# A change to a kernel

A Trainium2 kernel in raw Bass. Each change is traced through the code before it is run; then its result is given, and at the end why.

## The inputs

From the reference program:

~~~python
D_MODEL = 1024
BATCH = 1
SEQ = 1024
DEPTH = 1
N_META = 16
SSM_WIDTH = D_MODEL // 2
SSM_GROUP = 16
SSM_GROUPS = SSM_WIDTH // SSM_GROUP
SSM_STATE = 64
MLSTM_WIDTH = D_MODEL // 2
MLSTM_HEADS = 4
MLSTM_HEAD_DIM = MLSTM_WIDTH // MLSTM_HEADS
MLSTM_CHUNK = 64
QK_CONV = 4
FFN_DIM = 2816
FFN_CONV = 3
NORM_EPS = 1e-6
PAD_LOG_INPUT_GATE = -1e4
IN_WIDTHS = (SSM_WIDTH, MLSTM_WIDTH, MLSTM_WIDTH, MLSTM_WIDTH, MLSTM_WIDTH, MLSTM_HEADS, MLSTM_HEADS, D_MODEL, D_MODEL)
IN_SPLITS = tuple(int(s) for s in np.cumsum(IN_WIDTHS)[:-1])
N_IN = int(sum(IN_WIDTHS))
HEAD_DIM = 64
D_MIX = D_MODEL
RWKV_WIDTH = D_MIX // 2
ATTN_WIDTH = D_MIX - RWKV_WIDTH
RWKV_HEADS = RWKV_WIDTH // HEAD_DIM
ATTN_HEADS = ATTN_WIDTH // HEAD_DIM
W_LORA = max(32, int(round(1.8 * RWKV_WIDTH ** 0.5 / 32)) * 32)
A_LORA = max(32, int(round(1.8 * RWKV_WIDTH ** 0.5 / 32)) * 32)
G_LORA = max(32, int(round(0.6 * RWKV_WIDTH ** 0.8 / 32)) * 32)
ATTN_COLS = 3 * ATTN_WIDTH
def setup_inputs(seed=0):
    out = dict(first_inputs(seed))
    for name, value in second_inputs(seed + 1).items():
        if name != "x":
            out[name + "_2"] = value
    return out
def setup_inputs(seed=0):
    import zlib
    import numpy as np
    out = dict(_drawn_inputs(seed))
    spreads = {}
    factors = {}
    for name, (base, spread) in spreads.items():
        noise = np.random.default_rng([zlib.crc32(name.encode()), seed]).standard_normal(out[name].shape)
        drawn = base * np.exp(spread * noise) if base else spread * noise
        out[name] = jnp.asarray(drawn.astype(out[name].dtype))
    for name, factor in factors.items():
        out[name] = (out[name] * factor).astype(out[name].dtype)
    return out
~~~

## The kernel

This version passes the check below. Parts that the changes do not touch are left out, as marked.

~~~python
from contextlib import ExitStack
import numpy as np
import concourse.bass as bass
from concourse import mybir
F = mybir.dt.float32
R = mybir.dt.float32r
ALU = mybir.AluOpType
ACT = mybir.ActivationFunctionType
AX_X = mybir.AxisListType.X
MUL, ADD, SUB, MAX, MIN = ALU.mult, ALU.add, ALU.subtract, ALU.max, ALU.min
T1 = 1040
CH1 = [(0, 264), (264, 264), (528, 512)]
T2 = 1024
CH2 = [(0, 512), (512, 512)]
CHN = [(14, 258), (272, 256), (528, 512)]
HALVES = (0, 1)
TT1 = [(128 * i, min(128, T1 - 128 * i)) for i in range(9)]
NB = 130
FQ = [(0, 6), (6, 6), (12, 5), (17, 5)]
MAGIC = 12582912.0
TWO_PI_HI = 6.28125
# ... lines 22 to 28 stand in the diff
    for name, n in (("g_mix_pre", 8), ("g_mix_post", 8), ("wqk", 32), ("bqk", 8), ("bgate", 1), ("g_head", 4),
                    ("ssm_d", 4), ("g_ffn_pre", 8), ("g_ffn_post", 8), ("fconv", 66), ("fcb", 22),
                    ("mix_norm", 8), ("smix", 14), ("w0", 4), ("a0", 4), ("k_k", 4), ("k_a", 4), ("r_k", 4),
                    ("ln_w", 4), ("ln_b", 4), ("attn_g", 4), ("ffn_norm", 8), ("fconv2", 66), ("fcb2", 22),
                    ("final", 8)):
        VCOLS[name] = (at, n)
        at += n
    return at
NV = _vec_layout()
END = "end of all"
class Signal:
    def __init__(self, sem):
        self.sem, self.n, self.at, self.total = sem, 0, {}, 0
    def value(self, event):
        if isinstance(event, int):
            return event
        if event == END:
            return self.total
        return self.at.get(event, 0) if self.total == 0 else self.at[event]
class Issued:
    def __init__(self, ins):
        self.ins = ins
    def then_inc(self, sig, event=None, by=1):
# ... lines 52 to 57 left out
class Lane:
# ... lines 59 to 75 left out
    def slots(self, n):
        for _ in range(n if self.fine else 0):
            self.due += self.fine
            while self.due >= 1:
                self.due -= 1
                self.step()
    def drain(self):
        while self.bg:
            self.step()
# ... lines 85 to 178 left out
def load_weight(D, K, i):
    if i < len(K.plan):
        _, src, kt = K.plan[i]
# ... lines 182 to 184 left out
        D.dma(K.raws[i % 2][:, 0:kt * 128], src).then_inc(K.raw[i % 2], ("in", i), by=16)
def split_act(A, K, i):
    if i < len(K.plan):
        kt = K.plan[i][2]
# ... lines 189 to 191 left out
        A.cp(K.his[i % 3][:, 0:kt * 128], K.raws[i % 2][:, 0:kt * 128]).then_inc(K.w.act, ("hi", i))
# ... lines 193 to 197 left out
            K.w.dve, ("lo", i))
def next_tile(L, K, ahead):
    i = L.tile
    L.tile += 1
    if i and ahead is not None:
        ahead(L, K, i + (4 if ahead is load_weight else 2))
    return i
def dense(P, K, S, name, m, kt, X, ready, chunks, ids=None):
    i = next_tile(P, K, None)
    assert K.plan[i][0] == name, (i, K.plan[i], name)
    shape = lambda t: t[:, 0:kt * 128].rearrange("p (k n) -> p k n", k=kt)
    wh, wl = shape(K.his[i % 3]), shape(K.los[i % 3])
    P.wait_ge(K.w.act, ("hi", i))
    P.wait_ge(K.w.dve, ("lo", i))
    for c, (c0, cn) in zip(ids or range(len(chunks)), chunks):
        b = K.fg.take(P, (name, m, c))
        op = None
        for k in range(kt):
            ready(k, c)
            x, y = X.hi(k, c0, cn), X.lo(k, c0, cn)
# ... lines 218 to 230 stand in the diff
    def __init__(self, tiles):
        self.t, self.n, self.read = tiles, {}, {}
    def take(self, L, user, writer):
        n = self.n.get(L, 0)
        self.n[L] = n + 1
        old = self.read.get((n - len(self.t)))
        if writer and old:
            for sig, event in old:
                L.wait_ge(sig, event)
        return n, self.t[n % len(self.t)]
    def done(self, n, *events):
        self.read[n] = events
def normalise_dve(V, K, S, H, rs, c, c0, cn, gname, tmp):
    for k in range(8):
        n, b = tmp.take(V, k, True)
        V.stt(b[:, 0:cn], H[:, k, c0:c0 + cn], K.vec(gname, k), rs[:, c0:c0 + cn], MUL, MUL).then_inc(S.dve, ("y", c, k))
        if k % 2 == 0:
            V.wait_ge(S.act, ("hi", c, k))
            V.tt(S.X.lo(k, c0, cn), b[:, 0:cn], S.X.hi(k, c0, cn).bitcast(F), SUB).then_inc(S.dve, ("lo", c, k))
            tmp.done(n, (S.dve, ("lo", c, k)))
# ... lines 251 to 268 left out
    for c, (c0, cn) in enumerate(chunks):
# ... lines 270 to 273 left out
    for c, (c0, cn) in enumerate(chunks):
# ... lines 275 to 288 left out
def pause(n):
    for _ in range(n):
        yield
def prenorm_pe(P, K):
# ... lines 293 to 295 left out
    for k in range(8):
        for c, (c0, cn) in enumerate(CH1):
# ... lines 298 to 300 left out
        P.step(K0)
def prenorm_act(A, K):
    S = K.pn
    for k in range(8):
        A.wait_ge(K.x[k], "x")
        for c, (c0, cn) in enumerate(CH1):
# ... lines 307 to 309 left out
        A.step(K0)
    A.table(LN_EXP)
    for c, (c0, cn) in enumerate(CH1):
# ... lines 313 to 315 left out
    for c, (c0, cn) in enumerate(CH1):
        normalise_act(A, K, S, c, c0, cn, K.tmp1)
def prenorm_dve(V, K):
    S = K.pn
    V.step(8 * K0)
    K.tmp1.n[V] = 24
    for c, (c0, cn) in enumerate(CH1):
# ... lines 323 to 325 left out
    for c, (c0, cn) in enumerate(CH1):
        normalise_dve(V, K, S, K.HB, K.rs0, c, c0, cn, "g_mix_pre", K.tmp1)
def prenorm_pool(G, K):
    K.tmp1.n[G] = 24
    for c, (c0, cn) in enumerate(CH1):
# ... lines 331 to 341 left out
    s.V = K.VX[:, 0:8 * NB].rearrange("p (r c) -> p r c", r=2)
# ... lines 343 to 412 left out
def ssm_pe(P, K):
# ... lines 414 to 419 left out
    yield from pause(PRE)
    for j in range(4):
# ... lines 422 to 445 left out
        yield from pause(MID)
# ... lines 447 to 460 left out
        yield from pause(POST)
def ssm_act(A, K):
# ... lines 463 to 470 left out
    yield from pause(PRE)
    for j in range(4):
# ... lines 473 to 482 left out
        yield from pause(MID - 1)
# ... lines 484 to 491 left out
        yield from pause(POST)
def ssm_dve(V, K):
# ... lines 494 to 583 left out
    yield from pause(PRE - 14)
    for j in range(4):
# ... lines 586 to 634 left out
        if j < 3:
# ... lines 636 to 638 left out
            yield from pause(MID - 18)
        else:
            yield from pause(MID - 4)
        yield from pause(8)
        yield from pause(POST)
# ... lines 644 to 660 left out
IN1 = ([("u", m) for m in range(4)] + [("v", m) for m in range(4)] + [("o", m) for m in range(4)]
       + [(n, h) for h in range(4) for n in ("q", "k")] + [("g", m) for m in range(NG)])
# ... lines 663 to 694 left out
        for c, (c0, cn) in enumerate(CH1):
# ... lines 696 to 737 left out
    for c, (c0, cn) in enumerate(CH1):
# ... lines 739 to 747 left out
    for sig in (K.in1.pe, K.in1.act, K.in1.dve, K.ssm.pe, K.ssm.act, K.ssm.dve, K.ssm.pool, K.pn.pool, *K.s1):
        L.wait_ge(sig, END)
def glu_pe(P, K):
    def ready(k, c):
        P.wait_ge(K.glu.act, ("hi", c, k))
        P.wait_ge(K.glu.dve if k % 2 == 0 else K.glu.pool, ("lo", c, k))
    for m in range(4):
        dense(P, K, K.glu, "glu", m, 4, K.G2, ready, CH1)
def glu_act(A, K):
    S = K.glu
    in1_over(A, K)
    splits_act(A, S, [K.HB[:, 4 + m, 0:T1] for m in range(4)], K.G2, CH1, ya_ready(A, K))
    for m in range(4):
        next_tile(A, K, split_act)
        for c, (c0, cn) in enumerate(CH1):
            n = 3 * m + c
            A.wait_ge(S.pe, ("glu", m, c))
            if n >= 2:
                A.wait_ge(S.dve, ("glu", n - 2))
            A.act(K.glus[n % 2][:, 0:cn], K.fg["glu", m, c][:, 0:cn], ACT.Sigmoid).then_inc(S.act, ("glu", n))
            K.fg.done(("glu", m, c), S.act, ("glu", n))
            A.tick()
def glu_dve(V, K):
    S = K.glu
# ... lines 772 to 774 left out
    for m in range(4):
        next_tile(V, K, split_dve)
        for c, (c0, cn) in enumerate(CH1):
            n = 3 * m + c
            V.wait_ge(S.act, ("glu", n))
            y = K.HB[:, 4 + m, c0:c0 + cn]
            V.tt(y, y, K.glus[n % 2][:, 0:cn], MUL).then_inc(S.dve, ("glu", n))
            V.tick()
def glu_pool(G, K):
    in1_over(G, K)
    splits_rest(G, K.glu, 1, K.glu.pool, [K.HB[:, 4 + m, 0:T1] for m in range(4)], K.G2, CH1, ya_ready(G, K))
def gate_views(K):
    g = Kernel()
    g.f, g.i = K.HB[32:36, 3, :], K.HB[0:4, 3, :]
    g.a, g.b, g.c = K.HB[32:36, 0, :], K.HB[32:36, 1, :], K.HB[32:36, 2, :]
    g.B, g.u, g.m = K.HB[0:4, 0, :], K.HB[0:4, 1, :], K.HB[0:4, 2, :]
    g.negM = K.HB[0:4, 3, :]
    return g
def mgates_pe(P, K):
    S, g = K.mg, gate_views(K)
# ... lines 795 to 801 stand in the diff
    for j, (t0, tn) in enumerate(TT1):
        P.tp(b[0:tn, 8 * j:8 * j + 4], g.u[:, t0:t0 + tn], K.ident[0:4, 0:4])
        op = P.tp(b[0:tn, 8 * j + 4:8 * j + 8], g.B[:, t0:t0 + tn], K.ident[0:4, 0:4])
    op.then_inc(S.pe, "turned")
def mgates_act(A, K):
    S, g = K.mg, gate_views(K)
    yield
    A.wait_ge(K.gt.dve, END)
    A.act(g.a, g.f, ACT.Abs).then_inc(S.act)
    A.after(S.act)
    A.act(g.a, g.a, ACT.Exp, scale=-1.0).then_inc(S.act)
    A.after(S.act)
    A.act(g.a, g.a, ACT.Ln, bias=K.one[32:36, :]).then_inc(S.act, "ln")
    yield
# ... lines 816 to 822 stand in the diff
    A.cp(K.UC[:, 0:8, :], v[:, 0:8, 0:4]).then_inc(S.act)
    A.cp(K.EC[:, 0:8, :], v[:, 0:8, 4:8]).then_inc(S.act)
    A.cp(K.UC[0:16, 8, :], v[0:16, 8, 0:4]).then_inc(S.act)
    A.cp(K.EC[0:16, 8, :], v[0:16, 8, 4:8]).then_inc(S.act, "UC")
    K.sb.done("gates", S.act, "UC")
def mgates_dve(V, K):
    S, g = K.mg, gate_views(K)
    d = S.dve
    yield
    V.wait_ge(S.act, "ln")
    V.stt(g.b, g.f, 0.0, g.a, MIN, SUB).then_inc(d)
    yield
    V.mset(g.c, 1.0).then_inc(d)
    V.after(d)
    V.scan(g.a, g.c, g.b, 0.0, MUL, ADD).then_inc(d)
    V.after(d)
    V.vcopy(g.B, g.a).then_inc(d)
    V.after(d)
    V.tt(g.u, g.i, g.B, SUB).then_inc(d)
    yield
    V.after(d)
    V.mset(g.negM, 0.0).then_inc(d)
    V.after(d)
    V.scan(g.m, g.negM, g.u, 0.0, ADD, MAX).then_inc(d)
# ... lines 847 to 853 stand in the diff
IN2 = [("g", m) for m in range(NG, 16)]
def in2_pe(P, K):
# ... lines 856 to 862 stand in the diff
    glu_over(A, K)
    for n, (name, m) in enumerate(IN2):
        next_tile(A, K, split_act)
        if n >= 2:
            A.wait_ge(K.s2[n % 2], ("out", n - 2))
        for c, (c0, cn) in enumerate(CH1):
            A.wait_ge(S.pe, (name, m, c))
            A.act(K.S2[n % 2][:, c0:c0 + cn], K.fg[name, m, c][:, 0:cn], ACT.Sigmoid).then_inc(S.act, (name, m, c))
            K.fg.done((name, m, c), S.act, (name, m, c))
            A.tick()
        A.after(S.act)
        A.dma(spill_place(K, name, m), K.S2[n % 2][:, 0:T1]).then_inc(K.s2[n % 2], ("out", n), by=16)
def in2_dve(V, K):
    glu_over(V, K)
    for name, m in IN2:
        next_tile(V, K, split_dve)
        for c in range(3):
            V.tick()
def in2_sp(D, K):
    for name, m in IN2:
# ... lines 883 to 885 left out
def mlstm_sp(D, K):
# ... lines 887 to 897 left out
    for h in range(4):
# ... lines 899 to 912 left out
        yield from pause(HN)
# ... lines 914 to 919 left out
def mlstm_pe(P, K):
    S = K.ml
    g = gate_views(K)
    for h in range(4):
        q, k, V = K.m_q[h % 2], K.m_k[h % 2], K.m_V
# ... lines 925 to 934 left out
        P.wait_ge(K.mg.dve, "negM")
        for c, (c0, cn) in enumerate(CH1):
# ... lines 937 to 939 left out
        for i, c0, cn in SCORE:
# ... lines 941 to 957 left out
        yield from pause(HN)
# ... lines 959 to 966 left out
def mlstm_act(A, K):
    S = K.ml
    for h in range(4):
# ... lines 970 to 984 left out
        for c, (c0, cn) in enumerate(CH1):
# ... lines 986 to 1008 left out
        yield from pause(HN // 2)
        A.wait_ge(S.dve, ("ms", h))
        A.act(K.m_small[:, 1, :], K.m_small[:, 1, :], ACT.Sqrt, bias=K.eps6, scale=1.0 / 128).then_inc(S.act, ("sd", h))
        yield from pause(HN - HN // 2)
        yield
        yield from pause(3)
def mlstm_dve(V, K):
    S = K.ml
    d = S.dve
    for h in range(4):
# ... lines 1019 to 1021 left out
        V.wait_ge(K.mg.act, "UC")
# ... lines 1023 to 1065 left out
        yield from pause(HN - 2)
# ... lines 1067 to 1092 left out
    for sig in (K.in2.pe, K.in2.act, K.ml.pe, K.ml.act, K.ml.dve, K.ml.pool, *K.s2):
# ... lines 1094 to 1106 left out
def merge_act(A, K):
# ... lines 1108 to 1110 left out
    for part, srcs, Y in (("a", ya, K.YA), ("b", yb, K.YB)):
        for c, (c0, cn) in enumerate(CHN):
            for k, src in enumerate(srcs):
                if part == "a":
                    A.wait_ge(K.glu.dve, END)
# ... lines 1116 to 1119 left out
        for c0, cn in WIDE:
# ... lines 1121 to 1127 left out
        for c, (c0, cn) in enumerate(CHN):
# ... lines 1129 to 1138 left out
        for c, (c0, cn) in enumerate(CHN):
# ... lines 1140 to 1144 left out
        for c, (c0, cn) in enumerate(CHN):
# ... lines 1146 to 1154 left out
        for c0, cn in WIDE:
# ... lines 1156 to 1175 left out
    for sig in (*K.s1, *K.s2):
# ... lines 1177 to 1186 left out
    for sig in (K.me.pe, K.me.act, K.me.dve, K.me.pool):
# ... lines 1188 to 1193 left out
        c0, cn = self.cols[c]
        return [(0, cn)] if cn <= 512 else [(0, 258), (258, cn - 258)]
    def h(self, m, c):
        c0, cn = self.cols[c]
        return self.H[:, m, c0:c0 + cn]
def squares_act(A, N, c, m, source):
    S, cn = N.S, N.cols[c][1]
    if m > 2:
        A.wait_ge(S.dve, ("acc", c, m - 2))
    for sig, event in source:
        A.wait_ge(sig, event)
    out = N.sq[(m - 1) % 2] if m else N.acc[c]
    A.act(out[:, 0:cn], N.h(m, c), ACT.Square).then_inc(S.act, ("sq", c, m))
def squares_dve(V, N, c, m):
    S, cn = N.S, N.cols[c][1]
    if m:
        V.wait_ge(S.act, ("sq", c, m))
        V.after(S.dve)
        V.tt(N.acc[c][:, 0:cn], N.acc[c][:, 0:cn], N.sq[(m - 1) % 2][:, 0:cn], ADD).then_inc(S.dve, ("acc", c, m))
def root_pe(P, K, N, c, name, last):
    P.wait_ge(N.S.dve, last)
    for n, (o, on) in enumerate(N.pieces(c)):
        b = K.sb.take(P, (N.S.name, name, c, n))
        P.mm(b[:, 0:on], K.ones, N.acc[c][:, o:o + on], True, True).then_inc(N.S.pe, (name, c))
def root_act(A, K, N, c, name):
    A.table(LN_EXP)
    for n, (o, on) in enumerate(N.pieces(c)):
        A.wait_ge(N.S.pe, (name, c))
        A.root(N.S.act, N.rs[:, o:o + on], K.sb[N.S.name, name, c, n][:, 0:on], K.eps6, 1.0 / 1024, ("root", name, c))
        K.sb.done((N.S.name, name, c, n), N.S.act, ("root", name, c))
# ... lines 1224 to 1263 stand in the diff
            V.after(d)
            V.tt(N.acc[c][:, 0:cn], N.acc[c][:, 0:cn], N.t[(m - 1) % 2][:, 0:cn], ADD).then_inc(d, ("acc2", c, m))
    for m in range(8):
        V.wait_ge(S.act, ("root", "sum", c))
# ... lines 1268 to 1279 stand in the diff
    d = S.dve
    def rest(k):
        if k % 2 == 0:
            V.wait_ge(S.act, ("hi", c, k))
            V.tt(N.X.lo(k, *N.cols[c]), N.t[k % 2][:, 0:cn], N.X.hi(k, *N.cols[c]).bitcast(F), SUB).then_inc(d, ("lo", c, k))
    for k in range(8):
        V.wait_ge(S.act, ("root", name, c))
        if k >= 2:
            V.wait_ge(d if k % 2 == 0 else S.pool, ("lo", c, k - 2))
# ... lines 1289 to 1295 stand in the diff
    for k in range(1, 8, 2):
        G.wait_ge(S.act, ("hi", c, k))
        G.tt(N.X.lo(k, *N.cols[c]), N.t[k % 2][:, 0:cn], N.X.hi(k, *N.cols[c]).bitcast(F), SUB).then_inc(
            S.pool, ("lo", c, k))
def joined_pool(G, K, N, c, res, come, out, stored, event):
    S = N.S
    for m in range(8):
        G.wait_ge(S.dve, ("g", c, m))
        G.wait_ge(K.hin[c][m], come)
        G.tt(N.h(m, c), N.h(m, c), res[m], ADD).then_inc(S.pool, ("h", c, m))
    normed_pool(G, N, c)
    for m in range(8):
        G.wait_ge(S.pool, ("h", c, m))
        G.dma(out(m, c), N.h(m, c)).then_inc(stored[m], event, by=16)
def half_pieces(c):
    return ([0, 1], CHN[0:2]) if c == 0 else ([2], CHN[2:3])
def out1_pe(P, K):
    S = K.n2
    def ready(k, c):
        P.wait_ge(K.me.act, ("X", k, 528 if c == 2 else 14))
        P.wait_ge(K.me.dve, ("X", k, 528 if c == 2 else 14))
    for c in HALVES:
        ids, cols = half_pieces(c)
        for m in range(8):
            dense(P, K, S, "wout", m, 8, K.X, ready, cols, ids)
        S.pe.at["wout", c] = S.pe.n
        P.bg.append(joined_pe(P, K, K.N2, c))
        P.fine = 1
def out1_act(A, K):
    S = K.n2
    me_over(A, K)
    for c in HALVES:
        ids, cols = half_pieces(c)
# ... lines 1329 to 1335 stand in the diff
            squares_act(A, K.N2, c, m, [(S.act, ("h", c, m))])
        A.bg.append(joined_act(A, K, K.N2, c, lambda L, c=c: L.wait_ge(S.pe, ("wout", c))))
        A.fine = 1
def out1_dve(V, K):
    S = K.n2
    me_over(V, K)
    for c in HALVES:
# ... lines 1343 to 1349 stand in the diff
def out1_pool(G, K):
    me_over(G, K)
    for c in HALVES:
        joined_pool(G, K, K.N2, c, K.n2x[c], ("n2", c), lambda m, c: K.h1[:, m, WIDE[c][0]:WIDE[c][0] + WIDE[c][1]], K.hs, "h1")
def out1_sp(D, K):
    me_over(D, K)
    for c, (c0, cn) in enumerate(WIDE):
        for m in range(8):
            D.dma(K.n2x[c][m], K.I["x1"][:, m, c0:c0 + cn]).then_inc(K.hin[c][m], ("n2", c), by=16)
    for m in range(16):
        next_tile(D, K, load_weight)
def ffn_items():
    for g, (f0, nf) in enumerate(FQ):
        if g == len(FQ) - 1:
            for c in HALVES:
                for i in range(f0, f0 + nf):
                    yield "gu", i, g, [c]
                for m in range(8):
                    yield "d", m, g, [c]
            continue
# ... lines 1370 to 1385 left out
def ffn_pe(P, K, f, ready):
    S = f.S
    for kind, i, g, cs in ffn_items():
        f0, nf = FQ[g]
        if kind == "gu":
            ids, cols = [], []
            for c in cs:
                ids, cols = ids + f.gate[c][0], cols + f.gate[c][1]
            dense(P, K, S, f.name + "g", i, 8, f.X, lambda k, n: ready(k, f.half[n]), cols, ids)
            dense(P, K, S, f.name + "u", i, 8, f.X, always, [f.cols[c] for c in cs], cs)
            continue
        for n, c in enumerate(cs):
# ... lines 1398 to 1405 left out
            for k in range(nf):
                P.wait_ge(S.dve, ("lo", f0 + k, c))
                x, y = f.PH[c][:, k, :], f.PL[c][:, k, :]
                P.mm(b[:, 0:512], wh[:, k, :], x, k == 0, False)
                P.mm(b[:, 0:512], wh[:, k, :], y, False, False)
                op = P.mm(b[:, 0:512], wl[:, k, :], x, False, k == nf - 1)
                if k < nf - 1:
                    P.slots(1)
            op.then_inc(S.pe, (f.name + "d", g, i, c))
            K.used[t] = (S.pe, (f.name + "d", g, i, c))
            S.pe.at["down", g, c] = S.pe.n
            P.slots(1)
        if g == LAST and i == 7:
            f.after_pe(P, cs[0])
def ffn_act(A, K, f, before):
    S = f.S
    before(A)
    for kind, i, g, cs in ffn_items():
        f0, nf = FQ[g]
        next_tile(A, K, split_act)
        if kind == "gu":
            k = i - f0
            for c in cs:
# ... lines 1429 to 1435 stand in the diff
                    ps = K.fg[f.name + "g", i, p]
                    A.wait_ge(S.pe, (f.name + "g", i, p))
                    A.cp(G[:, at:at + cn], ps[:, 0:cn]).then_inc(S.act, ("gate", i, c))
                    if c == 0 and p == f.gate[0][0][-1]:
                        A.cp(f.halo[:, i, :], ps[:, cn - 2:cn]).then_inc(S.act, ("halo", i))
                    K.fg.done((f.name + "g", i, p), S.act, ("gate", i, c) if c else ("halo", i))
                if f.start[c]:
                    if c:
                        A.wait_ge(S.act, ("halo", i))
                    A.cp(G[:, 0:2], f.halo[:, i, :] if c else K.zero2).then_inc(S.act, ("gate", i, c))
            for c in cs:
                C = f.C[TURN[i, c] % 4]
                A.wait_ge(S.dve, ("conv", i, c))
                A.act(C[:, :], C[:, :], f.kind).then_inc(S.act, ("bend", i, c))
            next_tile(A, K, split_act)
            for c in cs:
                A.slots(8)
                if g:
                    A.wait_ge(S.pe, ("down", g - 1, c))
                elif k == 0:
# ... lines 1456 to 1459 left out
        for c in cs:
            A.slots(nf)
            if g == 0 and f.copies:
                if i == 0:
                    for sig in K.hs:
                        A.wait_ge(sig, "h1")
                c0, cn = f.cols[c]
                A.wait_ge(S.pe, (f.name + "d", g, i, c))
                A.cp(K.HB[:, i, c0:c0 + cn], K.fg[f.name + "d", g, i, c][:, 0:cn]).then_inc(S.act, ("h", i, c))
                K.fg.done((f.name + "d", g, i, c), S.act, ("h", i, c))
        if g == LAST:
            squares_act(A, f.N, cs[0], i, [(S.dve, ("d", g, i, cs[0]))])
            if i == 7:
                f.after_act(A, cs[0])
def ffn_dve(V, K, f, before):
    S = f.S
    d = S.dve
    before(V)
    for kind, i, g, cs in ffn_items():
        f0, nf = FQ[g]
        next_tile(V, K, split_dve)
        if kind == "gu":
            k = i - f0
            w = lambda j: K.vec(f.vconv, 3 * i + j)
# ... lines 1484 to 1490 stand in the diff
                V.ts(C[:, :], G[:, 2:514], w(2), K.vec(f.vcb, i), MUL, ADD).then_inc(d)
                V.after(d)
                V.stt(C[:, :], G[:, 1:513], w(1), C[:, :], MUL, ADD).then_inc(d)
                V.after(d)
                V.stt(C[:, :], G[:, 0:512], w(0), C[:, :], MUL, ADD).then_inc(d, ("conv", i, c))
            next_tile(V, K, split_dve)
            for c in cs:
                C = f.C[TURN[i, c] % 4]
                V.slots(8)
                V.wait_ge(S.act, ("bend", i, c))
                V.wait_ge(S.pe, (f.name + "u", i, c))
                V.tt(C[:, :], C[:, :], K.fg[f.name + "u", i, c][:, 0:512], MUL).then_inc(d, ("up", i, c))
                K.fg.done((f.name + "u", i, c), d, ("up", i, c))
            for c in cs:
                C = f.C[TURN[i, c] % 4]
                V.wait_ge(S.act, ("hi", i, c))
                V.tt(f.PL[c][:, k, :], C[:, :], f.PH[c][:, k, :].bitcast(F), SUB).then_inc(d, ("lo", i, c))
            continue
        for c in cs:
            V.slots(nf)
# ... lines 1511 to 1531 left out
    for sig in (K.n2.pe, K.n2.act, K.n2.dve, K.n2.pool):
        L.wait_ge(sig, END)
def f1_over(L, K):
    for sig in (K.f1.pe, K.f1.act, K.f1.dve):
# ... lines 1536 to 1540 left out
    for sig in K.hs:
# ... lines 1542 to 1572 left out
    for sig in (K.n3.act, K.n3.dve, K.n3.pool, K.n3.pe):
        L.wait_ge(sig, END)
def in3_act(A, K):
# ... lines 1576 to 1579 left out
    for t in IN3:
        c, name, i = t
        next_tile(A, K, split_act)
        A.slots(8)
# ... lines 1584 to 1613 left out
def in3_dve(V, K):
# ... lines 1615 to 1617 left out
    for t in IN3:
        c, name, i = t
        next_tile(V, K, split_dve)
        V.slots(8)
# ... lines 1622 to 1694 left out
        for sig in (S.pe, S.act, S.dve, S.pool):
            if sig is not own:
                L.wait_ge(sig, ("end", u - 1))
def rwkv_pe(P, K, g):
    D, S = K.rw[g], K.rws[g]
    x = Half(D)
    for u, (j, hf) in enumerate(halves(g)):
# ... lines 1702 to 1710 left out
        yield from pause(Q1)
# ... lines 1712 to 1717 left out
        yield from pause(Q2)
# ... lines 1719 to 1742 left out
        yield from pause(Q3)
# ... lines 1744 to 1818 left out
        yield from pause(Q4)
# ... lines 1820 to 1822 left out
        yield from pause(1 + Q4)
# ... lines 1824 to 1827 left out
        yield from pause(1 + Q4)
# ... lines 1829 to 1832 left out
def rwkv_act(A, K, g):
# ... lines 1834 to 1836 left out
    for u, (j, hf) in enumerate(halves(g)):
# ... lines 1838 to 1845 left out
        yield from pause(Q1)
# ... lines 1847 to 1852 left out
        yield from pause(Q2)
# ... lines 1854 to 1860 left out
        A.act(x.lw, x.cum, ACT.Exp, scale=-1.0).then_inc(a, ("e3", u))
# ... lines 1862 to 1882 left out
        yield from pause(Q3)
# ... lines 1884 to 1906 left out
        yield from pause(Q4)
        yield from pause(1 + Q4)
# ... lines 1909 to 1912 left out
        yield from pause(1 + Q4)
        a.at["end", u] = a.n
def rwkv_dve(V, K, g):
# ... lines 1916 to 1920 left out
    for u, (j, hf) in enumerate(halves(g)):
# ... lines 1922 to 1930 left out
        yield from pause(Q1)
# ... lines 1932 to 1945 left out
        yield from pause(Q2)
# ... lines 1947 to 1973 left out
        yield from pause(Q3)
# ... lines 1975 to 2032 left out
        yield from pause(Q4)
# ... lines 2034 to 2038 left out
        yield from pause(1 + Q4)
# ... lines 2040 to 2047 left out
        yield from pause(1 + Q4)
# ... lines 2049 to 2053 left out
def rwkv_pool(G, K, g):
    D, S = K.rw[g], K.rws[g]
    x = Half(D)
    for u, (j, hf) in enumerate(halves(g)):
        half_over(G, S, u, S.pool)
        yield from pause(7 + Q1 + Q2)
# ... lines 2060 to 2076 left out
def attention_sp(D, K):
    S = K.at
    for j in range(4):
# ... lines 2080 to 2092 left out
        yield from pause(2 + Q5)
        yield
def attention_pe(P, K):
    S, ps = K.at, K.atb
    for j in range(4):
        yield
        V = K.aA[(18 * j) % 2]
# ... lines 2100 to 2137 left out
        yield from pause(2 + Q5)
# ... lines 2139 to 2145 left out
def attention_act(A, K):
    S, ps = K.at, K.atb
    a = S.act
    for j in range(4):
# ... lines 2150 to 2187 left out
        yield from pause(2 + Q5)
        yield
def attention_dve(V, K):
    S, ps = K.at, K.atb
    d = S.dve
    for j in range(4):
# ... lines 2194 to 2232 left out
        yield from pause(2 + Q5)
# ... lines 2234 to 2240 left out
    for sig in (K.in3.pe, K.in3.act, K.in3.dve, *K.pst):
        L.wait_ge(sig, END)
    for sig in K.hs:
        L.wait_ge(sig, ("h2", 1))
def braid(streams):
    late, step = streams[1], 0
    while streams:
        step += 1
        for s in list(streams):
            if s is late and step < LAG:
# ... lines 2251 to 2266 left out
def heads_pool(G, K):
    S = K.rl.pool
    in3_over(G, K)
    G.mset(K.reset[:, :], 1.0).then_inc(S)
    G.after(S)
    G.mset(by64(K.reset[:, :])[:, :, 0:1], 0.0).then_inc(S)
    G.after(S)
    G.mset(K.qz[64:128, 0, :], 0.0).then_inc(S)
    G.after(S)
    G.mset(K.qz[0:64, 1, :], 0.0).then_inc(S)
    streams = [rwkv_pool(G, K, 0), rwkv_pool(G, K, 1)]
    braid(streams)
def heads_sp(D, K):
    in3_over(D, K)
    D.dma(K.wl[:, :], K.I["lora_wa"]).then_inc(K.lora, by=16)
    D.dma(K.gl[:, :], K.I["lora_g"]).then_inc(K.lora, by=16)
    D.dma(K.amask[:, :], K.I["a_mask"]).then_inc(K.a_mask, by=16)
    braid([rwkv_sp(D, K, 0), rwkv_sp(D, K, 1), attention_sp(D, K)])
def heads_over(L, K):
    for S in (*K.rws, K.at):
# ... lines 2287 to 2309 stand in the diff
    heads_over(P, K)
    def ready(k, c):
        P.wait_ge(S.act, ("hi", c, k))
        P.wait_ge(S.dve if k % 2 == 0 else S.pool, ("lo", c, k))
    for c in HALVES:
        for m in range(8):
            dense(P, K, S, "wout2", m, 8, K.X2, ready, [CH2[c]], [c])
        S.pe.at["wout2", c] = S.pe.n
        P.bg.append(plain_pe(P, K, K.N5, c))
        P.fine = 1
def out2_act(A, K):
    S = K.n4
    heads_over(A, K)
    splits_act(A, S, [K.HB[:, m, 0:T2] for m in range(8)], K.X2, CH2, lambda k: None)
    for c in HALVES:
        for m in range(8):
            next_tile(A, K, split_act)
            A.slots(8)
            squares_act(A, K.N5, c, m, [(S.dve, ("h", c, m))])
        A.bg.append(plain_act(A, K, K.N5, c, lambda L, c=c: L.wait_ge(S.pe, ("wout2", c))))
        A.fine = 1
def out2_dve(V, K):
# ... lines 2332 to 2334 left out
    for c in HALVES:
        c0, cn = CH2[c]
        for m in range(8):
            next_tile(V, K, split_dve)
            V.slots(8)
            V.wait_ge(K.hin[c][m], ("n4", c))
            V.wait_ge(S.act, ("hi", c, m))
            V.wait_ge(S.dve if m % 2 == 0 else S.pool, ("lo", c, m))
            V.wait_ge(S.pe, ("wout2", m, c))
            V.tt(K.HB[:, m, c0:c0 + cn], K.n4x[c][m], K.fg["wout2", m, c][:, 0:cn], ADD).then_inc(S.dve, ("h", c, m))
            K.fg.done(("wout2", m, c), S.dve, ("h", c, m))
            squares_dve(V, K.N5, c, m)
        V.bg.append(plain_dve(V, K, K.N5, c, "ffn_norm", lambda L, c=c: L.wait_ge(S.pe, ("wout2", c))))
        V.fine = 1
def out2_pool(G, K):
    S = K.n4
    heads_over(G, K)
    splits_rest(G, S, 1, S.pool, [K.HB[:, m, 0:T2] for m in range(8)], K.X2, CH2, lambda k: None)
    for c in HALVES:
        normed_pool(G, K.N5, c)
def out2_sp(D, K):
    heads_over(D, K)
    for c, (c0, cn) in enumerate(CH2):
        for m in range(8):
            D.dma(K.n4x[c][m], K.h2[:, m, c0:c0 + cn]).then_inc(K.hin[c][m], ("n4", c), by=16)
# ... lines 2360 to 2377 stand in the diff
        yield
def last_sp(D, K):
    for c, (c0, cn) in enumerate(CH2):
        for m in range(8):
            D.wait_ge(K.n6.dve, ("out", c, m))
            D.dma(K.out[:, m, c0:c0 + cn], K.HB[:, m, c0:c0 + cn]).then_inc(K.outs, by=16)
    D.wait_ge(K.outs, END)
    for m in range(8):
        D.wait_ge(K.hs[m], END)
def make_signals(K):
    for name in ("pn", "in1", "ssm", "glu", "mg", "in2", "ml", "me", "n2", "f1", "n3", "in3", "rl", "at", "n4", "n5", "f2", "n6"):
        K.stages[name] = Stage(K, name)
    t = K.stages
    K.pn, K.in1, K.ssm, K.glu, K.mg, K.in2, K.ml = [t[n] for n in ("pn", "in1", "ssm", "glu", "mg", "in2", "ml")]
    K.me, K.n2, K.f1, K.n3, K.in3, K.rl = [t[n] for n in ("me", "n2", "f1", "n3", "in3", "rl")]
    K.at, K.n4, K.n5, K.f2, K.n6 = [t[n] for n in ("at", "n4", "n5", "f2", "n6")]
    K.rws = [Stage(K, f"rw{g}") for g in range(2)]
    K.w, K.gt, K.c = Kernel(), Kernel(), Kernel()
    K.w.act, K.w.dve = K.named("w_act"), K.named("w_dve")
    K.gt.pe, K.gt.dve = K.named("gt_pe"), K.named("gt_dve")
    K.c.cst, K.c.vec, K.c.pool, K.c.dve = [K.named("c_" + n) for n in ("cst", "vec", "pool", "dve")]
    several = lambda name, n: [K.named(f"{name}{i}") for i in range(n)]
    K.raw, K.x, K.hs = several("w_raw", 2), several("x_in", 8), several("h_out", 8)
    K.hin = [several("h_inA", 8), several("h_inB", 8)]
    K.s1, K.s2, K.m_ld, K.mgl = several("s1_out", 2), several("s2_out", 2), several("qk_in", 2), several("mg_in", 3)
    K.pst = several("p_out", 4)
    K.gpad, K.ssm_ld, K.m_v, K.rotl = [K.named(n) for n in ("gpad", "ssm_in", "vo_in", "rot_in")]
    K.lora, K.a_mask, K.a_ld, K.outs = [K.named(n) for n in ("lora_in", "mask_in", "a_in", "outs")]
def make_memory(K, nc, cx):
    I = K.I
    dram = lambda name, n, T: [nc.dram_tensor(f"{name}{i}", [128, T], F).ap() for i in range(n)]
    K.mq, K.mo, K.rkv, K.attn = dram("mq", 12, T1), dram("mo", 20, T1), dram("rkv", 12, T2), dram("attn", 12, T2)
    K.h1, K.h2 = [nc.dram_tensor(f"h{i}", [128, 8, T], F).ap() for i, T in ((1, T1), (2, T2))]
    ps = [cx.enter_context(nc.psum_tensor(f"ps{i}", [128, 512], F)) for i in range(8)]
    K.fg, K.sb, K.atb = Banks(ps[0:4]), Banks(ps[4:8]), Banks(ps[4:8])
    K.rw = [Kernel(), Kernel()]
    for g in range(2):
        K.rw[g].ps, K.rw[g].ld = Banks(ps[2 * g:2 * g + 2]), K.named(f"rw{g}_in")
    K.rings = [K.fg, K.sb, K.atb, K.rw[0].ps, K.rw[1].ps]
# ... lines 2417 to 2419 left out
    K.HB, vecs, cst, small = sb("HB", [128, 8, T1]), sb("vecs", [128, NV]), sb("cst", [128, 1224]), sb("small", [128, 8])
    K.vec = lambda name, i: vecs[:, VCOLS[name][0] + i:VCOLS[name][0] + i + 1]
    K.vecs, K.cst, K.small = vecs, cst, small
    K.ident, K.ones, K.ones64 = cst[:, 0:128], cst[:, 128:256], cst[:, 256:384]
    K.triu_neg, K.perm, K.mtri = cst[:, 384:512], cst[:, 512:640], cst[:, 640:768]
    K.levels = cst[:, 768:1216].rearrange("p (a x) -> p a x", x=64)
    K.mask64, K.mask16 = cst[:, 1216:1218], cst[:, 1218:1220]
    K.eps6, K.eps64, K.one, K.zero2 = small[:, 0:1], small[:, 1:2], small[:, 2:3], small[:, 4:6]
    K.raws = [sb(f"w_raw{i}", [128, 1024]) for i in range(2)]
    K.his = [sb(f"w_hi{i}", [128, 1024], R) for i in range(3)]
    K.los = [sb(f"w_lo{i}", [128, 1024], R) for i in range(3)]
# ... lines 2431 to 2433 left out
    K.X = Split([sb("XHA", [128, 8, 528], R), sb("XHB", [128, 8, 512], R)], [sb("XLA", [128, 8, 528], R), sb("XLB", [128, 8, 512], R)], 528)
    K.pn.X = K.X
    with ExitStack() as outer:
        ob = scope(outer)
        K.UC, K.EC = ob("UC", [128, 9, 4]), ob("EC", [128, 9, 4])
# ... lines 2439 to 2460 left out
    with ExitStack() as c4:
        sb = scope(c4)
        K.YA, K.YB = [Whole(*[sb(f"y{n}_{h}", [128, 4, T1], R) for h in "hl"]) for n in "ab"]
        K.mgt = tiles(sb, "mg", 3, 512)
# ... lines 2465 to 2485 left out
    f.gate, f.half, f.start = [([0, 1], CHN[0:2]), ([2], CHN[2:3])], {0: 0, 1: 0, 2: 1}, [0, 2]
    K.N2, K.N3 = norm(K.n2, f, 1, WIDE, K.X), norm(K.n3, f, 0, WIDE3, K.X)
    f.N = K.N3
    K.n2x = [residuals(f, 0, 514), residuals(f, 1, 512)]
    K.n3x = [residuals(f, 0, 512), [t[:, 0:512] for t in f.G + f.C]]
    place = lambda c, at, n: f.hf[1][:, at:at + n] if c == 0 else f.lf[1][:, at:at + n]
    K.pG, K.pS = [place(0, 0, 513), place(0, 513, 513)], [place(0, 1026 + 512 * i, 512) for i in range(3)] + [place(1, 0, 512)]
    K.prt, K.prot = place(1, 512, 512), place(1, 1024, 2048).rearrange("p (a t) -> p a t", a=2)
    K.halo3 = cst[:, 384:398]
# ... lines 2495 to 2498 left out
        K.ident2 = sb("ident2", [128, 64])
        K.WA2, K.GD2, K.wl, K.gl = sb("r_WA", [64, 1024]), sb("r_GD", [96, 1024]), sb("r_wl", [64, 512]), sb("r_gl", [96, 512])
        K.reset = sb("r_reset", [128, 512])
# ... lines 2502 to 2506 left out
        K.amask, K.amx, K.aden = sb("a_mask", [128, 1024]), sb("a_mx", [128, 16]), sb("a_den", [128, 16])
        K.qz, K.ak, K.aVT = sb("a_qz", [128, 2, 1024]), sb("a_k", [128, 1024]), sb("a_VT", [128, 1024])
        K.aA, K.aPT = tiles(sb, "a_A", 2, 1024), tiles(sb, "a_PT", 2, 1024)
    sb = scope(cx)
    K.X2 = Split([sb("X2HA", [128, 8, 512], R), sb("X2HB", [128, 8, 512], R)], [sb("X2LA", [128, 8, 512], R), sb("X2LB", [128, 8, 512], R)], 512)
    f = K.F2 = mixer(cx, "2")
    f.name, f.S, f.X, f.cols, f.kind, f.vconv, f.vcb, f.copies = "ffn2", K.f2, K.X2, CH2, ACT.Silu, "fconv2", "fcb2", False
    f.gate, f.half, f.start = [([0], CH2[0:1]), ([1], CH2[1:2])], {0: 0, 1: 1}, [2, 2]
    K.N5, K.N6 = norm(K.n5, f, 1, CH2, K.X2), norm(K.n6, f, 0, CH2, None)
# ... lines 2516 to 2547 left out
def sync_program(D, K):
# ... lines 2549 to 2557 left out
    D.rate = RM
    D.step()
    in2_sp(D, K)
    D.drain()
# ... lines 2562 to 2569 left out
def pool_program(G, K):
# ... lines 2571 to 2581 left out
    G.drain()
    glu_pool(G, K)
    mgates_pool(G, K)
    mlstm_pool(G, K)
    merge_pool(G, K)
    out1_pool(G, K)
    join1_pool(G, K)
    heads_pool(G, K)
    out2_pool(G, K)
def act_program(A, K):
    A.dma(K.cst[:, :], K.I["cst"]).then_inc(K.c.cst, by=16)
    A.dma(K.vecs[:, :], K.I["vecs"]).then_inc(K.c.vec, by=16)
    A.bg.append(ssm_act(A, K))
    A.step()
    for i in range(3):
        split_act(A, K, i)
    A.wait_ge(K.c.pool, END)
    A.wait_ge(K.c.vec, END)
    prenorm_act(A, K)
    A.hold, A.rate = False, RS
    in1_act(A, K)
    A.drain()
    gates_act(A, K)
# ... lines 2605 to 2611 stand in the diff
    A.drain()
    merge_act(A, K)
    out1_act(A, K)
    ffn_act(A, K, K.F1, lambda L: None)
    in3_act(A, K)
    A.drain()
    A.fine = 0
    heads_act(A, K)
    out2_act(A, K)
    ffn_act(A, K, K.F2, lambda L: None)
    A.drain()
def dve_program(V, K):
    V.bg.append(ssm_dve(V, K))
    V.step()
    for i in range(3):
        split_dve(V, K, i)
    V.wait_ge(K.c.cst, END)
    V.wait_ge(K.c.vec, END)
    prenorm_dve(V, K)
    V.hold, V.rate = False, RS
    in1_dve(V, K)
    V.drain()
    gates_dve(V, K)
# ... lines 2635 to 2641 stand in the diff
    V.bg.append(mlstm_dve(V, K))
    V.rate = RM
    in2_dve(V, K)
    V.drain()
    merge_dve(V, K)
    out1_dve(V, K)
    ffn_dve(V, K, K.F1, lambda L: None)
    in3_dve(V, K)
    V.drain()
    V.fine = 0
    heads_dve(V, K)
    out2_dve(V, K)
    ffn_dve(V, K, K.F2, lambda L: L.wait_ge(K.n4.dve, END))
    V.drain()
def pe_program(P, K):
    P.bg.append(ssm_pe(P, K))
    P.step()
    P.wait_ge(K.c.cst, END)
    prenorm_pe(P, K)
    P.hold, P.rate = False, RS
    in1_pe(P, K)
    P.drain()
    gates_pe(P, K)
# ... lines 2665 to 2671 stand in the diff
    in2_pe(P, K)
    P.drain()
    P.rate = 1
    merge_pe(P, K)
    out1_pe(P, K)
    ffn_pe(P, K, K.F1, normalised(P, K.n2))
    in3_pe(P, K)
    P.drain()
    P.fine = 0
    heads_pe(P, K)
    out2_pe(P, K)
    ffn_pe(P, K, K.F2, normalised(P, K.n5))
    P.drain()
def build(nc, I, out):
    with ExitStack() as cx:
        K = Kernel()
        K.I, K.out, K.all, K.stages, K.used, K.plan = I, out, [], {}, {}, list(weight_plan(I))
        def signal(name):
            K.all.append(Signal(cx.enter_context(nc.semaphore("s_" + name))))
            return K.all[-1]
# ... lines 2692 to 2718 left out
def weight_plan(I):
# ... lines 2720 to 2729 left out
    yield from gates[:NG]
    yield "gates", I["w_gates"][0], 8
    for m in range(4):
        yield "glu", I["w_glu"][m], 4
    yield from gates[NG:]
# ... lines 2735 to 2880 left out
~~~

## The check

Each version is built for the chip and then run in the instruction-level simulator with its race detector on. The run must end, and the outputs must be finite and agree with the reference within bounds. A version can fail by a data race, a semaphore race, a deadlock, NaN or inf, wrong values, a read of memory that it has not written, or a refusal by the build. The simulator fills memory that was never written with NaN and refuses most reads of bytes that still belong to an earlier tile.

## Change 1, to the kernel above

~~~diff
--- before.py
+++ after.py
@@ -22,7 +22,7 @@
 TWO_PI_LO = 0.0019353071795864769
 SC = float(128 ** -0.5)
 LN_EXP = 6
-LAG, K0, RS, RM, NG, PRE, MID, POST, HN, Q1, Q2, Q3, Q4, Q5 = 20, 1, 3, 4, 2, 18, 18, 8, 8, 1, 1, 1, 1, 1
+LAG, K0, RS, RM, NG, PRE, MID, POST, HN, Q1, Q2, Q3, Q4, Q5 = 20, 1, 3, 5, 4, 42, 18, 8, 8, 1, 1, 1, 1, 1
 VCOLS = {}
 def _vec_layout():
     at = 0
@@ -218,13 +218,15 @@
             P.mm(b[:, 0:cn], wh[:, k, :], x, k == 0, False)
             P.mm(b[:, 0:cn], wh[:, k, :], y, False, False)
             op = P.mm(b[:, 0:cn], wl[:, k, :], x, False, k == kt - 1)
-            if k < kt - 1:
+            if k < kt - 1 and turns_at(cn, k):
                 P.slots(1)
         op.then_inc(S.pe, (name, m, c))
         K.used[i] = (S.pe, (name, m, c))
         P.slots(1)
         if not P.fine:
             P.tick()
+def turns_at(cn, k):
+    return cn > 300 or k % 2
 def always(k, c):
     pass
 class Temps:
@@ -795,7 +797,7 @@
     yield
     yield
     yield
-    yield from pause(3)
+    yield from pause(10)
     b = K.sb.take(P, "gates")
     P.wait_ge(S.act, "exp")
     P.wait_ge(S.dve, "negM")
@@ -816,7 +818,7 @@
     yield
     A.wait_ge(S.dve, "Bm")
     A.act(g.B, g.B, ACT.Exp, scale=-1.0).then_inc(S.act, "exp")
-    yield from pause(3)
+    yield from pause(10)
     A.wait_ge(S.pe, "turned")
     A.wait_ge(S.pool, END)
     v = K.sb["gates"][:, 0:72].rearrange("p (a c) -> p a c", c=8)
@@ -847,7 +849,7 @@
     V.after(d)
     V.ts(g.negM, g.m, -1.0, None, MUL).then_inc(d, "negM")
     V.tt(g.B, g.B, g.m, ADD).then_inc(d, "Bm")
-    yield from pause(3)
+    yield from pause(10)
 def mgates_pool(G, K):
     G.mset(K.UC[:, 8, :], -1e30).then_inc(K.mg.pool)
     G.mset(K.EC[:, 8, :], 1.0).then_inc(K.mg.pool)
@@ -856,7 +858,7 @@
     for name, m in IN2:
         dense(P, K, K.in2, name, m, 8, K.X, always, CH1)
 def glu_over(L, K):
-    for sig in (K.glu.pe, K.glu.act, K.glu.dve, K.glu.pool, K.mg.pe, K.mg.act, K.mg.dve, K.mg.pool):
+    for sig in (K.glu.pe, K.glu.act, K.glu.dve, K.glu.pool):
         L.wait_ge(sig, END)
 def in2_act(A, K):
     S = K.in2
@@ -1224,40 +1226,37 @@
 def root_dve(V, N, c, name):
     V.wait_ge(N.S.act, ("root", name, c))
 def joined_pe(P, K, N, c):
-    yield from pause(4)
+    yield from pause(7)
     root_pe(P, K, N, c, "sum", ("acc", c, 7))
-    yield from pause(8)
-    yield from pause(8)
-    yield from pause(8)
+    yield from pause(37)
     root_pe(P, K, N, c, "sum2", ("acc2", c, 7))
-    yield from pause(16)
+    yield from pause(18)
 def joined_act(A, K, N, c, free):
     S, cn = N.S, N.cols[c][1]
-    yield from pause(7)
+    yield from pause(9)
     free(A)
     root_act(A, K, N, c, "sum")
-    yield from pause(5)
+    yield from pause(6)
     for m in range(8):
         if m > 2:
             A.wait_ge(S.dve, ("acc2", c, m - 2))
         A.wait_ge(S.pool, ("h", c, m))
         out = N.t[(m - 1) % 2] if m else N.acc[c]
         A.act(out[:, 0:cn], N.h(m, c), ACT.Square).then_inc(S.act, ("sq2", c, m))
-        yield
-    yield from pause(11)
+        yield from pause(3)
+    yield from pause(6)
     root_act(A, K, N, c, "sum2")
-    yield from pause(5)
+    yield from pause(3)
     for k in range(8):
         A.wait_ge(S.dve, ("y", c, k))
         A.cp(N.X.hi(k, *N.cols[c]), N.t[k % 2][:, 0:cn]).then_inc(S.act, ("hi", c, k))
-        yield
+        yield from pause(2)
 def joined_dve(V, K, N, c, gain, gnext, free):
     S, cn = N.S, N.cols[c][1]
     d = S.dve
-    yield from pause(8)
+    yield from pause(11)
     free(V)
     root_dve(V, N, c, "sum")
-    yield from pause(4)
     def add(m):
         if m:
             V.wait_ge(S.act, ("sq2", c, m))
@@ -1268,12 +1267,13 @@
         V.stt(N.h(m, c), N.h(m, c), K.vec(gain, m), N.rs[:, 0:cn], MUL, MUL).then_inc(d, ("g", c, m))
         if m >= 2:
             add(m - 2)
-        yield
+        yield from pause(3)
+    yield
     add(6)
+    yield from pause(3)
     add(7)
-    yield from pause(12)
+    yield from pause(7)
     root_dve(V, N, c, "sum2")
-    yield from pause(4)
     yield from normed_dve(V, K, N, c, gnext, "sum2")
 def normed_dve(V, K, N, c, gnext, name):
     S, cn = N.S, N.cols[c][1]
@@ -1289,7 +1289,7 @@
         V.stt(N.t[k % 2][:, 0:cn], N.h(k, c), K.vec(gnext, k), N.rs[:, 0:cn], MUL, MUL).then_inc(d, ("y", c, k))
         if k:
             rest(k - 1)
-        yield
+        yield from pause(2)
     rest(7)
 def normed_pool(G, N, c):
     S, cn = N.S, N.cols[c][1]
@@ -1329,7 +1329,7 @@
         for m in range(8):
             next_tile(A, K, split_act)
             for n, (c0, cn) in zip(ids, cols):
-                A.slots(8)
+                A.slots(8 // len(ids))
                 A.wait_ge(S.pe, ("wout", m, n))
                 A.cp(K.HB[:, m, c0:c0 + cn], K.fg["wout", m, n][:, 0:cn]).then_inc(S.act, ("h", c, m))
                 K.fg.done(("wout", m, n), S.act, ("h", c, m))
@@ -1343,7 +1343,7 @@
         ids, cols = half_pieces(c)
         for m in range(8):
             next_tile(V, K, split_dve)
-            V.slots(8 * len(ids))
+            V.slots(8)
             squares_dve(V, K.N2, c, m)
         V.bg.append(joined_dve(V, K, K.N2, c, "g_mix_post", "g_ffn_pre", lambda L, c=c: L.wait_ge(S.pe, ("wout", c))))
         V.fine = 1
@@ -1429,7 +1429,7 @@
                 n = TURN[i, c]
                 G = f.G[n % 4]
                 for p, (c0, cn) in zip(*f.gate[c]):
-                    A.slots(8)
+                    A.slots(8 // len(f.gate[c][0]))
                     if n >= 4:
                         A.wait_ge(S.dve, ("conv", *AT_TURN[n - 4]))
                     at = f.start[c] + c0 - f.gate[c][1][0][0]
@@ -1484,7 +1484,7 @@
             for c in cs:
                 n = TURN[i, c]
                 G, C = f.G[n % 4], f.C[n % 4]
-                V.slots(8 * len(f.gate[c][0]))
+                V.slots(8)
                 V.wait_ge(S.act, ("gate", i, c))
                 if n >= 4:
                     V.wait_ge(d, ("lo", *AT_TURN[n - 4]))
@@ -2287,23 +2287,22 @@
         for sig in (S.pe, S.act, S.dve, S.pool):
             L.wait_ge(sig, END)
 def plain_pe(P, K, N, c):
-    yield from pause(4)
+    yield from pause(7)
     root_pe(P, K, N, c, "sum", ("acc", c, 7))
-    yield from pause(13)
+    yield from pause(21)
 def plain_act(A, K, N, c, free):
-    yield from pause(7)
+    yield from pause(9)
     free(A)
     root_act(A, K, N, c, "sum")
-    yield from pause(2)
+    yield from pause(3)
     for k in range(8):
         A.wait_ge(N.S.dve, ("y", c, k))
         A.cp(N.X.hi(k, *N.cols[c]), N.t[k % 2][:, 0:512]).then_inc(N.S.act, ("hi", c, k))
-        yield
+        yield from pause(2)
 def plain_dve(V, K, N, c, gain, free):
-    yield from pause(8)
+    yield from pause(11)
     free(V)
     root_dve(V, N, c, "sum")
-    yield
     yield from normed_dve(V, K, N, c, gain, "sum")
 def out2_pe(P, K):
     S = K.n4
@@ -2360,18 +2359,17 @@
     for m in range(16):
         next_tile(D, K, load_weight)
 def final_pe(P, K, N, c):
-    yield from pause(4)
+    yield from pause(7)
     root_pe(P, K, N, c, "sum", ("acc", c, 7))
-    yield from pause(13)
+    yield from pause(21)
 def final_act(A, K, N, c):
-    yield from pause(7)
+    yield from pause(9)
     A.wait_ge(K.f2.pe, ("down", LAST, 0))
     root_act(A, K, N, c, "sum")
     yield from pause(10)
 def final_dve(V, K, N, c):
-    yield from pause(8)
+    yield from pause(11)
     root_dve(V, N, c, "sum")
-    yield
     for m in range(8):
         V.wait_ge(N.S.act, ("root", "sum", c))
         V.stt(N.h(m, c), N.h(m, c), K.vec("final", m), N.rs[:, 0:512], MUL, MUL).then_inc(N.S.dve, ("out", c, m))
@@ -2605,7 +2603,6 @@
     A.bg.append(mgates_act(A, K))
     A.rate = 1
     glu_act(A, K)
-    A.drain()
     A.bg.append(mlstm_act(A, K))
     A.rate = RM
     in2_act(A, K)
@@ -2635,7 +2632,6 @@
     V.bg.append(mgates_dve(V, K))
     V.rate = 1
     glu_dve(V, K)
-    V.drain()
     glu_over(V, K)
     V.vcopy(K.sel4[:, :, :], K.cst[0:4, 1220:1224].unsqueeze(2).broadcast_to([4, 4, 128])).then_inc(K.c.dve, "sel4")
     V.wait_ge(K.c.dve, "sel4")
@@ -2665,7 +2661,6 @@
     P.bg.append(mgates_pe(P, K))
     P.rate = 1
     glu_pe(P, K)
-    P.drain()
     P.wait_ge(K.c.dve, "sel4")
     P.bg.append(mlstm_pe(P, K))
     P.rate = RM
~~~

### Trace

1. The hunks, in order.
   - Constants: RM 4→5, NG 2→4, PRE 18→42.
   - `dense`: slots are thinned by `turns_at`.
   - `mgates_pe/act/dve`: the tail goes from `pause(3)` to `pause(10)`. This touches bank "gates", UC and EC.
   - `glu_over`: drops the four `K.mg` signals.
   - `joined_*`, `normed_dve`, `plain_*`, `final_*`: new pause counts. These touch N.t, N.rs and N.acc.
   - `out1_act/dve` and `ffn_act/dve`: new slot counts.
   - The three programs lose the `drain()` between glu and the mlstm append.

2. NG=4. `IN1` takes `range(NG)`, `IN2` takes `range(NG, 16)`, and `weight_plan` yields `gates[:NG]` then `gates[NG:]`. IN1 has 4+4+4+8+4 = 24 tiles and IN2 has 12. The order of names agrees with `assert K.plan[i][0] == name`. `K.mo` has 20 tensors, for 4 "o" and 16 "g". The split stays consistent.

3. PRE=42. `pause(PRE)` on PE and ACT is 42 yields, and DVE has `pause(PRE - 14)` = 28, so all three grow by 24. MID is still 18 and `MID - 18` is 0. The ssm streams start later by the same amount, and `drain()` after in1 still finishes them. The ssm bodies are left out, so the fixed 14-step difference cannot be recounted. Equal shifts keep their relative order.

4. mgates steps. PE has three yields plus 10, so the transposes are in step 14. ACT has one yield, then Abs/Exp/Ln in step 2, two more yields, and Exp of B in step 4; the bank read is in step 14. DVE waits for "ln" in step 2, scans in step 3, and issues "negM" and "Bm" in step 4. glu gives 4×3 = 12 ticks at rate 1. After glu, all of DVE's mgates work is issued, while PE's transposes and ACT's copies fall in step 14, inside in2.

5. Does the sel4 handshake deadlock? PE runs `P.wait_ge(K.c.dve, "sel4")` before in2, so before its transposes. DVE issues sel4 after `glu_over`. Had `glu_over` still waited for `K.mg.pe` END, DVE would wait for PE and PE for DVE. That list now holds only glu signals. glu.act completes in ACT's twelve ticks, whose mgates part waits only for "Bm" (DVE step 4). Pool's glu work waits for in1 and glu sources. The cycle is absent.

6. What did the dropped mg waits protect?
   - mlstm_pe has `P.wait_ge(K.mg.dve, "negM")`.
   - mlstm_dve has `V.wait_ge(K.mg.act, "UC")`.
   - ACT's bank read waits for "turned" and for `S.pool` END, which covers the memsets of UC and EC.
   - The bank is released by `K.sb.done("gates", S.act, "UC")`.
   - in2_act writes K.S2, and mgates names, besides the constants `K.ident` and `K.one`, only HB rows 0–3, UC, EC and the bank.
   - An ACT read of UC inside mlstm_act would need some other order behind the copies, since the previous one was `glu_over` in in2_act. Lines 970–984 are left out, so this stays open and is not counted as a fault.

7. Does mlstm overtake mgates on one lane? Both sit in `bg`. `Lane.step` is left out. If the front stream is stepped first, PE, ACT and DVE all use two steps for the rest of mgates before mlstm, so their alignment is equal. SP has no such prefix and is two steps ahead, with RM=5 and three ticks per tile (15 steps per tile). SP loads weights four tiles ahead (`i + 4`), so two steps do not starve PE.

8. `turns_at` count. With kt=8 and cn ≤ 300, slots come at k=1,3,5 plus the final one: 4. With cn=512 there are 7+1 = 8.
   - out1 half 0 has widths 258 and 256, so 4+4 = 8 on PE. ACT has `8 // 2` twice and DVE has `V.slots(8)`.
   - Half 1 gives 8 on all three.
   - ffn1's gate has 4+4 for c=0 and 8 for c=1; ACT matches and DVE has 8 each. Up products are 512 wide and give 8.
   - ffn2's gate gives 8, and ACT has `8 // 1`.
   - Down is untouched at nf per half. The lanes stay equal.

9. joined steps, counted from 1.
   - PE: root sum at 8, root sum2 at 8+37 = 45, end at 63.
   - ACT: root at 10, square m at 16+3m (last 37), root sum2 at 37+3+6 = 46, copy k at 49+2k (last 63), end at 65.
   - DVE: scale m at 12+3m (last 33), add(6) at 37, add(7) at 40, sum2 at 47, y k at 47+2k, and rest(k−1) at 47+2k.

10. Dependencies. add(m−2) at 12+3m needs the square at 10+3m. Square m at 16+3m needs acc2 m−2 from 12+3m. PE at 45 needs acc2 7 from 40. ACT at 46 needs PE's 45, and DVE at 47 needs ACT's 46. Copy k at 49+2k needs y k from 47+2k. rest(k−1) at 47+2k needs copy k−1, also at 47+2k. That last pair is level, but ACT's copy needs only the y of two steps before, so it does not close a loop.

11. ACT needs 65 steps while half 1 gives 8×8 = 64. The second ACT stream may therefore lag by one. Then DVE at odd step s waits for ACT at s+1. A deadlock would need ACT to meet a foreground wait on DVE exactly between them, such as `("conv", i, c)`. Those waits stand at multiples of 8 in ffn's first group. The DVE steps with this wait are 49, 51, …, 63, all odd, so no boundary lies between s and s+1. The other waits have at least one step of margin and remain satisfied.

12. Is half 1 normalised before PE needs it? The last group visibly runs c=0 fully first. Group 0's order (lines 1370–1385) is left out. Six gate/up pairs on c=0 would give 6×16 = 96 slots against 65. This count is the one that shrank (24→16 per pair) while the stream grew from about 45, so it cannot be fully closed here. In the last group, c=1 gives 5×16+8×5 = 120 slots, enough for N3's first half.

13. Shared temporaries. N.rs is rewritten by ACT in half 1 only after ACT waited for `("y", 0, 7)`, the last DVE read. N.t[0] is rewritten by square 1 after Pool's `("h", 1, 1)`, which follows DVE's "g", issued after rest(7) of half 0, and Pool's own lo 7. The stretched pauses remove no wait.

14. plain and final. PE root at 8, ACT at 10, DVE at 12. y k is at 12+2k, copy k at 13+2k, and rest(k−1) at 12+2k against a copy at 11+2k. The last step is 29, within 64. In final, DVE's `("root", ...)` at 12 follows ACT's 10. Nothing is inverted.

15. Weighing. The arithmetic of pauses and slots balances on all lanes, and the dropped mg waits match the removed drains. The riskiest new access is the mlstm read of UC and EC while mgates finishes inside in2; `V.wait_ge(K.mg.act, "UC")` closes it on DVE. The open places are ACT's own UC read, the queue order in `Lane.step`, and group 0's item order. A race or a deadlock there is possible but not shown, and the forecast is a pass.

Verdict before the run: it passes the check (chance of passing: 73 in 100).

### Result

The version passed the check.

## Why change 1 passed

A near version deadlocked:

~~~text
DeadlockException: Deadlock detected!
simulate(): machine quiescent with 15 timeline(s) still parked — deadlock:
  Core 0: ACT waits for DVE, DVE waits for ACT.
  Core 0: ACT is stuck at I-5317 (Activation, kernel.py:115): s_n5_dve (Sem162) is 13 and must be >= 15. DVE I-10836 (TensorTensor, kernel.py:117) would add 1, but comes 1 instruction after I-10835, where DVE is stuck; 24 mo
~~~

From that version to this one:

~~~diff
--- before.py
+++ after.py
@@ -2288,21 +2288,20 @@
             L.wait_ge(sig, END)
 def plain_pe(P, K, N, c):
-    yield from pause(4)
+    yield from pause(7)
     root_pe(P, K, N, c, "sum", ("acc", c, 7))
-    yield from pause(13)
+    yield from pause(21)
 def plain_act(A, K, N, c, free):
-    yield from pause(7)
+    yield from pause(9)
     free(A)
     root_act(A, K, N, c, "sum")
-    yield from pause(2)
+    yield from pause(3)
     for k in range(8):
         A.wait_ge(N.S.dve, ("y", c, k))
         A.cp(N.X.hi(k, *N.cols[c]), N.t[k % 2][:, 0:512]).then_inc(N.S.act, ("hi", c, k))
-        yield
+        yield from pause(2)
 def plain_dve(V, K, N, c, gain, free):
-    yield from pause(8)
+    yield from pause(11)
     free(V)
     root_dve(V, N, c, "sum")
-    yield
     yield from normed_dve(V, K, N, c, gain, "sum")
 def out2_pe(P, K):
@@ -2361,16 +2360,15 @@
         next_tile(D, K, load_weight)
 def final_pe(P, K, N, c):
-    yield from pause(4)
+    yield from pause(7)
     root_pe(P, K, N, c, "sum", ("acc", c, 7))
-    yield from pause(13)
+    yield from pause(21)
 def final_act(A, K, N, c):
-    yield from pause(7)
+    yield from pause(9)
     A.wait_ge(K.f2.pe, ("down", LAST, 0))
     root_act(A, K, N, c, "sum")
     yield from pause(10)
 def final_dve(V, K, N, c):
-    yield from pause(8)
+    yield from pause(11)
     root_dve(V, N, c, "sum")
-    yield
     for m in range(8):
         V.wait_ge(N.S.act, ("root", "sum", c))
~~~

The easiest place to break was the pairing of `plain_act` with `normed_dve`, which now spends two steps per `k`. The deciding rule comes from the code: a wait must not precede, in slot order, foreground work that its partner needs before it reaches the awaited instruction.

In the near version ACT's copies were at step 10+k (`pause(7)`, `pause(2)`, one `yield` each). DVE's `y` k was at 10+2k. Half 1's foreground resumes every 8 slots.

By step 16 DVE has counted seven `acc`, y0 to y3, lo0 and lo2, which is 13, the message's value. Next comes half 1's `("acc", 1, 1)`, number 14, and only at step 18 y4, number 15. ACT's copy 4, at step 14, waits for 15. DVE's add waits for `("sq", 1, 1)`, which ACT issues only after step 16. That closes the cycle. The value 15 fits copy 4; the match of I-5317 and I-10836 to copy and add is likely, since the message prints no event names.

In this version `pause(9)`, `pause(3)` and `yield from pause(2)` put copy k at 13+2k. `pause(11)` puts `y` k at 12+2k. Each copy follows its `y` by one step, and `rest(k - 1)` at 12+2k follows copy k−1 at 11+2k. No wait points forward.

On a chip. No chip run of this version is shown, and a pass in the simulator leaves that open.

The trace in hindsight. The forecast was right. Step 14 decided it: its 12+2k, 13+2k and 11+2k recount correctly, and the near run shows what happens when that spacing is missing.

Step 5 is false in "waits only for "Bm"": within the twelve ticks `mgates_act` also has `A.wait_ge(K.gt.dve, END)`. The conclusion about the sel4 cycle stands.

Step 11 is false in its list "49, 51, …, 63": `rest(k)` waits only under `if k % 2 == 0`, so `rest(k - 1)` waits for ACT only at odd k, which are steps 49, 53, 57 and 61. These are still all odd, so its conclusion stands.

Step 7 counts SP as two steps ahead but leaves out the printed `D.step()` before `in2_sp`. If that call steps `mlstm_sp`, whose append is not printed, SP is three steps ahead.

Step 15 ranked the UC and EC reads as the riskiest, while the near version broke in `plain_act`.

Steps 7, 11 and 12 rested partly on the left-out `Lane.step`, SP program and group 0 order; step 6 left ACT's own UC reads open. The pass settles these for the simulator: no race or deadlock was found there.

To carry over. When a generator shared by interleaved engine streams changes its pauses, recount every partner's steps. Check that no wait stands before foreground work of the waiting engine that its partner needs before it reaches the awaited instruction.
